# Hybrid block: gated delta rule, latent attention, Strassen MLP and gated embedding

A Trainium2 kernel in Tile, and a series of changes to it. Each change is traced through the code, then its result is given.

The kernel handles 1024 tokens of width 1024 in steps named in `STEPS`; each step asserts that its needs are already done before its instructions are emitted. SBUF is cut into 1024-column slots under the tags `u`, `m`, `g`, `w` and `r`, with `HOMES` choosing the tag, and PSUM into the bank tags `a`, `p`, `c` and `o`, chosen by `TAGS`. Most matrix operands are split into high and low float32r parts, and their products are summed from two or three matmuls in PSUM, while the scalar, vector and GpSimd engines evacuate, split and normalise. The MLP uses seven Strassen-style block products, whose down half runs over the 56 entries of `order` with operands prepared two entries ahead; a gated embedding and the final norm follow. Semaphores and slot releases are generated from the tracked reads and writes of each tile.

## The inputs

The reference program's inputs, by name, type and shape:

~~~text
x: float32 [1, 1024, 1024]
p: float32 [1, 1, 1024, 256]
positions: int32 [1, 1024]
mix_norm_w: float32 [1, 1024]
w_in: float32 [1, 1024, 2480]
conv_w: float32 [1, 4, 1536]
A_log: float32 [1, 8]
dt_bias: float32 [1, 8]
gdn_norm_w: float32 [1, 64]
q_norm_w: float32 [1, 256]
w_q_b: float32 [1, 256, 768]
kv_norm_w: float32 [1, 128]
w_kv_b: float32 [1, 128, 1024]
mla_out_norm_w: float32 [1, 512]
w_out: float32 [1, 1024, 1024]
mlp_norm_w: float32 [1, 1024]
w_up: float32 [1, 1024, 4096]
w_down: float32 [1, 4096, 1024]
w_ple_proj: float32 [1, 256, 1024]
ple_post_norm_w: float32 [1, 1024]
ple_gate_norm_w: float32 [1, 1024]
w_ple_gate: float32 [1, 1024, 1024]
final_norm_w: float32 [1024]
~~~

## The kernel

This version passes the check below. Parts that the changes do not touch are left out, as marked.

~~~python
import math
from contextlib import ExitStack, nullcontext
import numpy as np
import concourse.bass as bass
import concourse.tile as tile
from concourse import mybir
from concourse._compat import with_exitstack
from concourse.masks import make_identity
F32 = mybir.dt.float32
F32R = mybir.dt.float32r
BF16 = mybir.dt.bfloat16
I32 = mybir.dt.int32
AF = mybir.ActivationFunctionType
ALU = mybir.AluOpType
AX = mybir.AxisListType
PSUM = bass.MemoryType.PSUM
DRAM = bass.MemoryType.DRAM
P = 128
T = 1024
NB = T // P
D = 1024
KT = D // P
FF = 4096
H = 8
C = 64
EPS = 1e-6
NEG = -1.0e30
ROPE = 32
SLOTS = {'u': 16, 'm': 8, 'g': 14, 'w': 7, 'r': 3}
BANKS = {'a': 4, 'p': 2, 'c': 1, 'o': 1}
HOMES = {'cst': 'r', 'gtmp': 'm', 'R': 'w', 'E': 'g', 'raw': 'r', 'sq': 'r', 'M': 'm', 'T': 'g', 'tw': 'g', 'W': 'm',
        'Uv': 'g', 'S': 'g', 'zq': 'g', 'ot': 'r', 'A': 'g', 'lat': 'u', 'kp': 'r', 'wpr': 'w', 'wph': 'w', 'qpe':
        'm', 'qpr': 'u', 'rw': 'w', 'qk0': 'm', 'qk1': 'm', 'qk2': 'm', 'qk3': 'm', 'pn': 'g', 'phl': 'w', 'oT': 'w',
        'rb': 'r', 'ple': 'g', 'plr': 'g', 'et': 'g', 'yr': 'g', 'xm': 'g', 'qT': 'g', 'kT': 'm', 'vT': 'g', 'rv':
        'm', 'kb': 'g', 'kd': 'g', 'R2': 'g', 'zq1': 'w', 'pth': 'r', 'V': 'u', 'pn0a': 'g', 'pn0b': 'g', 'mixrow':
        'm', 'yr2': 'w', 'xm7': 'm', 'wv1': 'w', 'wv0r': 'm', 'yr6': 'w', 'pn11': 'u', 'pn93': 'w', 'dump': 'g', 'R3':
        'm', 'c00': 'r', 'xm4': 'g', 'T3': 'g', 'xm6': 'r', 'x1': 'r', 'pn71': 'g', 'raw12': 'w', 'pn92': 'm', 'xm5':
        'g', 'pn6a': 'm', 'raw10': 'm', 'wn2': 'w', 'pn91': 'g', 'pn53': 'm', 'pn113': 'r', 'yr1': 'r', 'xm2': 'u',
        'pn8a': 'r', 'W2': 'g', 'raw7': 'm', 'kl2': 'w', 'h0': 'r', 'raw13': 'm', 'pn133': 'u', 'wp1r': 'r', 'qh6':
        'm', 'x3': 'u', 'x2': 'w',
        'fk': 'g', 'us': 'w', 'ts': 'w', 'dR': 'r', 'wu00': 'g', 'wu01': 'g', 'wuX': 'w', 'T52': 'm', 'T34':
        'm', 'T1u': 'm', 'T67': 'm', 'upC': 'r', 'D52': 'g', 'D1': 'g', 'D67': 'g', 'dA': 'w', 'dB': 'm',
        'b11': 'u', 'b22': 'u', 'b21g': 'g', 'b21m': 'm', 'b12g': 'g', 'b12m': 'm', 'uc2_0': 'u', 'uc2_1':
        'u', 'uc2_2': 'u', 'uc2_3': 'u', 'uc4_0': 'u', 'uc4_1': 'u', 'uc4_2': 'u', 'uc4_3': 'u', 'uc3_0': 'u',
        'uc3_1': 'u', 'uc3_2': 'u', 'uc3_3': 'u', 'uc5_0': 'u', 'uc5_1': 'u', 'uc5_2': 'u', 'uc5_3': 'u',
        'uc1_0': 'g', 'uc1_1': 'g', 'uc1_2': 'g', 'uc1_3': 'g', 'uc6_0': 'g', 'uc6_1': 'g', 'uc6_2': 'g',
        'uc6_3': 'g', 'uc7_0': 'g', 'uc7_1': 'g', 'uc7_2': 'g', 'uc7_3': 'g'}
TAGS = {'pc': 'pp', 'acc_m': 'a', 'pt_x': 'aco', 'pg': 'pp', 'pe': 'aco', 'acc_p': 'aac', 'pt_t': 'po', 'pcu': 'co',
        'pk': 'co', 'pw': 'c', 'px': 'o', 'pwt': 'co', 'put': 'co', 'pgr': 'ppco', 'pds': 'po', 'pq': 'cp', 'pav':
        'co', 'pt_y': 'c', 'pt_c': 'pp', 'pt_kp': 'aap', 'pv': 'ao', 'pv_q': 'p', 'pv_n': 'aap', 'pt_qp': 'p', 'ps_s':
        'aac', 'po_a': 'o', 'pt_p': 'p', 'pt_r': 'c', 'pss': 'co', 'pt_e': 'c', 'pe2': 'co', 'po': 'aac', 'po_o':
        'ac', 'pt_m': 'a', 'acc_u': 'p', 'po_d': 'a', 'pt_g': 'co', 'pgt': 'a', 'pm': 'a', 'um2': 'p', 'um4': 'co', 'um5':
        'a', 'um3': 'a', 'um1': 'a', 'um6': 'p', 'um7': 'co', 'dme': 'a', 'dmo': 'ppco'}
ENGS = {'sum': 'v', 'ul': 'p', 'us': 'p', 'rope': 'v', 'yl': 'p', 'os3': 'p', 'os5': 'p', 'w7': 'p', 'w13': 'p', 'dR2': 'v', 'os1': 'v', 'dR1': 'v',
        'wo': 'p', 'w4': 'p', 'w0': 'p', 'yl6_0': 'v', 'fb2': 'v', 'oe4': 'v', 'w10': 'v', 'oe7': 'p', 'wn': 'v',
        'yl4_1': 'p', 'w14': 'v', 'wv1': 'p', 'oe3': 'v', 'yl6_1': 'p', 'yl3_1': 'v', 'wn2': 'v', 'yl3_0': 'v',
        'yl5_1': 'v', 'wo6': 'p', 'oe5': 'p', 'wn1': 'p', 'yl2_0': 'p', 'ms': 'v', 'dR3': 'v', 'wo5': 'v', 'w6': 'v',
        'wo4': 'v', 'yl2_1': 'p', 'wn3': 'v', 'Sd': 'p', 'fb3': 'p', 'yl1_1': 'v', 'yl7_1': 'v', 'w1': 'v', 'dE': 'v',
        'wn0': 'p', 'ms1': 'p', 'zm': 'v', 'w8': 'v', 'zm12': 'p', 'yl5_0': 'v', 'Sd8': 'v', 'Sd9': 'v', 'Sd12': 'v'}
NGRP = 2
STEPS = """
ldx0 ldm0 start ldx2 ldx1 ldx7 ldx3 ldm1 mixcol ldm2 nx0 nx1 ldm3 ldx5 tx0_3 nx2 nx3 tx0_7 ldx4 tx0_0 tx0_1 tx1_6
tx0_5 tx0_4 columns tx1_7 tx1_1 spm0 spm2 nx5 tx0_2 masks spm3 tx1_0 spm1 tx0_6 tx1_4 nx7 ldx6 tx1_3 tx1_2 tx1_5
misc2 nx4 nx6 tx2_5 misc0 misc1 tx2_0 la00 tx2_2 tx2_1 wl7 tx2_3 misc3 tx2_7 tx2_4 tx2_6 misc6 wl4 misc5 misc4 misc7
gates ip4 cv4 wl5 ssk0_0 ssk0_1 ip5 dec0 dec1 cv5 wl0 ssk1_1 wl6 ip7 ssk1_0 wl1 ip6 cv7 dec3 wl2 ssk3_0 dec2 cv6
ssk2_1 wl10 ssk2_0 gk1 ssk3_1 cvals ip1 rotary cv1 cunit ip0 gk0 cv0 ssq0_0 ssq0_1 uu1 ip2 gk2 uu2 gk3 uu0 uu3 wl3
# ... lines 67 to 87 left out
NQK = 96
def f(ap):
    return ap.bitcast(F32)
# ... lines 91 to 102 left out
def hybrid_block(ctx: ExitStack, tc: tile.TileContext, x, p, positions, mix_norm_w, w_in, conv_w,
                 A_log, dt_bias, gdn_norm_w, q_norm_w, w_q_b, kv_norm_w, w_kv_b, mla_out_norm_w,
                 w_out, mlp_norm_w, w_up, w_down, w_ple_proj, ple_post_norm_w, ple_gate_norm_w,
                 w_ple_gate, final_norm_w, out):
    nc = tc.nc
    x, out, p = x[0], out[0], p[0, 0]
    w_in, conv_w, w_q_b, w_kv_b, w_out = w_in[0], conv_w[0], w_q_b[0], w_kv_b[0], w_out[0]
    w_up, w_down, w_ple_proj, w_ple_gate = w_up[0], w_down[0], w_ple_proj[0], w_ple_gate[0]
    const = ctx.enter_context(tc.tile_pool(name="const", bufs=1))
    slots = ctx.enter_context(tc.tile_pool(name="slots", bufs=1))
    sm = ctx.enter_context(tc.tile_pool(name="sm", bufs=2))
    dr = ctx.enter_context(tc.tile_pool(name="dr", bufs=1, space=DRAM))
    psm = ctx.enter_context(tc.tile_pool(name="psm", bufs=8, space=PSUM))
    def slot(tag, name, dt=F32):
        tag = HOMES.get(name, HOMES.get(tag, tag))
        return slots.tile([P, 1024], dt, tag=tag, name=name, bufs=SLOTS[tag])
    def eng(name):
        return nc.gpsimd if ENGS.get(name, ENGS.get(name.rstrip("0123456789_"), "p")) == "p" else nc.vector
    def pp_(name, i=0):
        tag = TAGS[name][i % len(TAGS[name])]
        return psm.tile([P, 512], F32, tag=tag, name=name, bufs=BANKS[tag])
    def ctile(name, shape, dt=F32):
        return const.tile(shape, dt, name=name)
    def rsqrt_(dst, src, scale, eps=EPS, power=-0.5):
        n = src.shape[-1]
        nc.gpsimd.tensor_scalar(out=dst, in0=src, scalar1=scale, scalar2=eps, op0=ALU.mult, op1=ALU.add)
        e = half_neg if power < 0 else half_pos
        nc.gpsimd.tensor_tensor(out=dst, in0=dst, in1=e[:, :n], op=ALU.pow)
    c_d = dr.tile([T, 416], F32, name="c_d")
    z_d = dr.tile([P, 4, T], F32, name="z_d")
    q_d = dr.tile([P, 4, T], F32, name="q_d")
    a_d = dr.tile([4, P, 1024], F32, name="a_d")
    u_d = dr.tile([4, P, 1024], F32, name="u_d")
    x_d = dr.tile([P, 3, 32, 32], F32, name="x_d")
    y_d = dr.tile([P, 8, T], F32, name="y_d")
    r_d = dr.tile([4, 16, P], F32, name="r_d")
    ep_d = dr.tile([T, D], F32, name="ep_d")
    h_d = dr.tile([NB, P, D], F32, name="h_d")
    i_d = [dr.tile([7, P, 2, 512], F32, name=f"i_d{q}") for q in range(FF // 512)]
    def norm_rows(src, ss_col, rstd_col, n, row, dst, dump=None):
        nc.scalar.activation(out=dst if dump is None else dump, in_=src, func=AF.Square, accum_out=ss_col)
        rsqrt_(rstd_col, ss_col, 1.0 / n)
        nc.vector.scalar_tensor_tensor(out=dst, in0=src, scalar=rstd_col, in1=row,
                                       op0=ALU.mult, op1=ALU.mult)
    def unit_rows(src, ss_col, rstd_col, n, dst, dump=None):
        nc.scalar.activation(out=dst if dump is None else dump, in_=src, func=AF.Square, accum_out=ss_col)
        rsqrt_(rstd_col, ss_col, 1.0 / n)
        nc.vector.tensor_scalar(out=dst, in0=src, scalar1=rstd_col, scalar2=None, op0=ALU.mult)
    def evac_split(src, hi, lo, scale=None):
        if scale is None:
            nc.scalar.copy(out=hi, in_=src)
            nc.vector.tensor_tensor(out=lo, in0=src, in1=f(hi), op=ALU.subtract)
        else:
            nc.scalar.activation(out=hi, in_=src, func=AF.Copy, scale=scale)
            nc.vector.scalar_tensor_tensor(out=lo, in0=src, scalar=scale, in1=f(hi), op0=ALU.mult, op1=ALU.subtract)
    def transpose_split(pt, srcs, hi, lo, scale=None):
        for i, s in enumerate(srcs):
            nc.tensor.transpose(pt[:, i * P:(i + 1) * P], s, ident)
        evac_split(pt[:, :len(srcs) * P], hi, lo, scale)
    def split_w(raw, hi, lo, name):
        nc.scalar.copy(out=hi, in_=raw)
        eng(name).tensor_tensor(out=lo, in0=raw, in1=f(hi), op=ALU.subtract)
    def load_rows(w, r0, name, tags="www"):
        raw = slot(tags[0], name + "r")
        nc.sync.dma_start(out=raw, in_=w[r0:r0 + P])
        hi, lo = slot(tags[1], name + "h", F32R), slot(tags[2], name + "l", F32R)
        split_w(raw, hi, lo, name)
        return hi, lo
    def load_cols(w, c0, name, tags="www"):
        raw = slot(tags[0], name + "r")
        nc.sync.dma_start(out=raw.rearrange("q (k c) -> q k c", k=KT),
                          in_=w[:, c0:c0 + P].rearrange("(k q) c -> q k c", q=P))
        hi, lo = slot(tags[1], name + "h", F32R), slot(tags[2], name + "l", F32R)
# ... lines 176 to 181 left out
    def hl(t):
        return t[:, 0:512], t[:, 512:1024]
# ... lines 184 to 198 left out
    def step(name, *needs):
        def add(fn):
            steps[name] = (needs, fn)
            return fn
        return add
    tl = {}
    def tile_(name, tag, dt=F32):
        if name not in tl:
            tl[name] = slot(tag, name, dt)
        return tl[name]
# ... lines 209 to 219 left out
    kp_d = dr.tile([2 * ROPE, T], F32R, name="kp_d")
    cU = ctile("cU", [P, 2, 1, 32])
    @step("start")
    def _():
        nc.gpsimd.memset(half_neg, -0.5)
        make_identity(nc, ident)
    @step("mixcol", "start")
    def _():
        mr = tile_("mixrow", "g")[0:KT, 0:P]
        nc.scalar.dma_start(out=mr, in_=mix_norm_w[0].rearrange("(k p) -> k p", p=P))
        pm = pp_("pm")
        nc.tensor.transpose(pm[:, 0:KT], mr, ident[0:KT, 0:KT])
        nc.scalar.copy(out=mixc, in_=pm[:, 0:KT])
    @step("masks", "start")
    def _():
        nc.gpsimd.memset(triU, 1.0)
        nc.gpsimd.affine_select(out=triU, in_=triU, compare_op=ALU.is_ge, fill=0.0, base=0,
                                pattern=[[1, P]], channel_multiplier=-1)
        nc.gpsimd.memset(triU[0:C, C:P], 0.0)
        nc.gpsimd.memset(striL, 1.0)
        nc.gpsimd.affine_select(out=striL, in_=striL, compare_op=ALU.is_gt, fill=0.0, base=0,
                                pattern=[[-1, P]], channel_multiplier=1)
        nc.gpsimd.memset(striL[C:P, 0:C], 0.0)
        nc.gpsimd.tensor_copy(out=m2[0:C], in_=triU[0:C, 0:C])
        nc.gpsimd.tensor_copy(out=m2[C:P], in_=triU[C:P, C:P])
        nc.gpsimd.memset(ones, 1.0)
        nc.gpsimd.memset(half_pos, 0.5)
        for pr in range(4):
            nc.gpsimd.memset(sums[pr], 0.0)
        nc.gpsimd.tensor_copy(out=identb, in_=ident)
        nc.gpsimd.memset(cmask, 0.0)
        nc.gpsimd.affine_select(out=cmask, in_=cmask, compare_op=ALU.is_ge, fill=NEG, base=0,
                                pattern=[[-1, P]], channel_multiplier=1)
# ... lines 253 to 257 left out
    def _():
        cols, par1, posi, alrow, dtrow = setup_parts()[:5]
        for i in range(2):
            nc.gpsimd.memset(par1[i], 0.0)
            nc.gpsimd.memset(par1[i][i * C:(i + 1) * C], 1.0)
        nc.gpsimd.memset(cols, 0.0)
        nc.sync.dma_start(out=cols[0:48], in_=conv_w.rearrange("k (m p) -> (k m) p", p=P))
        nc.sync.dma_start(out=cols[48:52], in_=mla_out_norm_w[0].rearrange("(k p) -> k p", p=P))
        for i in range(2):
            nc.sync.dma_start(out=cols[52:53, i * C:(i + 1) * C], in_=gdn_norm_w)
        nc.sync.dma_start(out=cols[64:64 + KT], in_=mlp_norm_w[0].rearrange("(k p) -> k p", p=P))
        nc.sync.dma_start(out=posi.bitcast(I32), in_=positions[0].rearrange("(b p) -> b p", p=P))
        nc.vector.tensor_copy(out=cols[96:96 + NB], in_=posi.bitcast(I32))
        nc.gpsimd.dma_start(out=alrow, in_=A_log[0].partition_broadcast(P))
        nc.gpsimd.dma_start(out=dtrow, in_=dt_bias[0].partition_broadcast(P))
        nc.gpsimd.dma_start(out=cnrow[:, 0:256], in_=q_norm_w[0].partition_broadcast(P))
        nc.gpsimd.dma_start(out=cnrow[:, 256:384], in_=kv_norm_w[0].partition_broadcast(P))
        pc = pp_("pc")
        nc.tensor.transpose(pc[:, :P], cols, ident)
        nc.scalar.copy(out=colT, in_=pc[:, :P])
    def cw(m, k):
        return colT[:, k * 12 + m:k * 12 + m + 1]
# ... lines 280 to 302 left out
    def tok_group(b):
        return next(i for i, (b0, b1) in enumerate(groups) if b0 <= b < b1)
    for b in range(NB):
        @step(f"ldx{b}")
        def _(b=b):
            nc.sync.dma_start(out=tile_(f"x{b}", "g"), in_=x[b * P:(b + 1) * P])
        @step(f"nx{b}", "start", f"ldx{b}")
        def _(b=b):
            xt = tl[f"x{b}"]
            unit_rows(xt, ssx[:, b:b + 1], rsx[:, b:b + 1], D, xt, tile_("dump", "g"))
        @step(f"misc{b}", "columns", *(f"tx{tok_group(b)}_{k}" for k in range(KT)), *(f"spm{kk}" for kk in range(4)))
        def _(b=b):
            misc(b)
    for kk in range(4):
        @step(f"ldm{kk}")
        def _(kk=kk):
            nc.sync.dma_start(out=tile_(f"mwr{kk}", "g")[:, :864].rearrange("q (k c) -> q k c", k=2),
                              in_=w_in[kk * 256:(kk + 1) * 256, 2048:2480].rearrange("(k q) c -> q k c", q=P))
        @step(f"spm{kk}", f"ldm{kk}")
        def _(kk=kk):
            misc_split(kk)
# ... lines 324 to 326 left out
            def _(b0=b0, b1=b1, k=k):
                g = b0 // 4
                uT[k, g] = tile_(f"uT{k}_{g}", "u", F32R)
                ts = slice((b0 % 4) * P, (b0 % 4) * P + (b1 - b0) * P)
                transpose_split(pp_("pt_x", k), [tl[f"x{b}"][:, k * P:(k + 1) * P] for b in range(b0, b1)],
                                *(t[:, ts] for t in hl(uT[k, g])), mixc[:, k:k + 1])
    def gt(name):
        return ctile(name, [P, 4, 2, 2, 4])
    def fl(t):
        return t.rearrange("q a e b r -> q (a e b r)")
    def at(t, b):
        return t[:, b // 2, :, b % 2, :].rearrange("q e r -> q r e")
# ... lines 339 to 390 left out
    def decay(bp):
        R = slot("R", f"R{bp}")
# ... lines 393 to 404 left out
    def _():
        rt = setup_parts()[6]
        r_a, r_n = (rt[:, i * 128:(i + 1) * 128].rearrange("q (b i) -> q b i", i=16) for i in range(2))
        inv = np.float32(10000.0) ** (-np.arange(0, ROPE, 2, dtype=np.float32) / np.float32(ROPE))
        for i in range(16):
            nc.vector.tensor_scalar(out=r_a[:, :, i], in0=colT[:, 96:96 + NB], scalar1=float(inv[i]), scalar2=None,
                                    op0=ALU.mult)
        MAGIC = 1.5 * 2.0 ** 23
        for mult in (4096.0, 1.0):
            nc.vector.tensor_scalar(out=r_n, in0=r_a, scalar1=1.0 / (2.0 * math.pi * mult), scalar2=None, op0=ALU.mult)
            nc.vector.tensor_scalar(out=r_n, in0=r_n, scalar1=MAGIC, scalar2=None, op0=ALU.add)
            nc.vector.tensor_scalar(out=r_n, in0=r_n, scalar1=MAGIC, scalar2=None, op0=ALU.subtract)
            for part in two_pi_parts(mult, 11, 4):
                nc.vector.scalar_tensor_tensor(out=r_a, in0=r_n, scalar=-part, in1=r_a, op0=ALU.mult, op1=ALU.add)
        LIM = 3.1415925
        nc.vector.tensor_scalar(out=r_a, in0=r_a, scalar1=LIM, scalar2=-LIM, op0=ALU.min, op1=ALU.max)
        nc.scalar.activation(out=sin_t, in_=r_a, func=AF.Sin)
        nc.vector.tensor_scalar(out=r_n, in0=r_a, scalar1=-1.0, scalar2=None, op0=ALU.mult)
        nc.vector.tensor_tensor(out=r_a, in0=r_a, in1=r_n, op=ALU.max)
        nc.vector.tensor_scalar(out=r_a, in0=r_a, scalar1=-1.0, scalar2=0.5 * math.pi, op0=ALU.mult, op1=ALU.add)
        nc.scalar.activation(out=cos_t, in_=r_a, func=AF.Sin)
# ... lines 426 to 428 left out
    for m in range(16):
        @step(f"wl{m}")
        def _(m=m):
            wq_[m] = load_cols(w_in, m * P if m < 12 else 1536 + (m - 12) * P, f"w{m}")
        @step(f"ip{m}", f"wl{m}", "columns", *(f"tx{g}_{k}" for g in range(len(groups)) for k in range(KT)))
        def _(m=m):
            hi, lo = wq_[m]
            acc = [pp_("acc_p") for _ in range(2)]
            channel_out(acc, hi, lo, uT)
            raw = slot("raw", f"raw{m}")
            for g in range(2):
                hs = slice(g * 512, (g + 1) * 512)
                if m >= 12:
                    nc.scalar.activation(out=raw[:, hs], in_=acc[g], func=AF.Silu)
                else:
                    nc.scalar.copy(out=raw[:, hs], in_=acc[g])
            tl[f"raw{m}"] = raw
        @step(f"cv{m}", f"ip{m}")
        def _(m=m):
            raw = tl[f"raw{m}"]
            if m >= 12:
                eng(f"zm{m}").tensor_scalar(out=raw, in0=raw, scalar1=colT[:, 52:53], scalar2=None, op0=ALU.mult)
                nc.sync.dma_start(out=z_d[:, m - 12], in_=raw)
                return
            cv = tile_(pname[m], pname[m][:2])
            nc.vector.tensor_scalar(out=cv, in0=raw, scalar1=cw(m, 3), scalar2=None, op0=ALU.mult)
            for s in (1, 2, 3):
                nc.vector.scalar_tensor_tensor(out=cv[:, s:], in0=raw[:, :1024 - s], scalar=cw(m, 3 - s),
                                               in1=cv[:, s:], op0=ALU.mult, op1=ALU.add)
            nc.scalar.activation(out=cv, in_=cv, func=AF.Silu)
# ... lines 459 to 464 left out
    def sumsq(name, pr, ss, g):
        sq = tile_("sq" + name, "sq")
        pt = four_blocks(tl[name], g)
        nc.scalar.activation(out=sq[:, g * 512:(g + 1) * 512], in_=pt, func=AF.Square)
# ... lines 469 to 476 left out
            def _(pr=pr, g=g):
                sumsq(kT[pr], pr, ss_k, g)
            @step(f"ssq{pr}_{g}", f"cv{pr}", "start")
            def _(pr=pr, g=g):
                sumsq(qT[pr], pr, ss_q, g)
    @step("cvals", "gates", *(f"ssk{pr}_{g}" for pr in range(4) for g in range(2)))
    def _():
        nc.vector.tensor_scalar(out=c_t, in0=ss_k, scalar1=EPS, scalar2=None, op0=ALU.add)
        nc.vector.reciprocal(out=c_t, in_=c_t)
        nc.vector.tensor_tensor(out=c_t, in0=c_t, in1=beta, op=ALU.mult)
        rsqrt_(fl(cnk), fl(ss_k), 1.0, power=0.5)
        nc.vector.tensor_tensor(out=cnk, in0=c_t, in1=cnk, op=ALU.mult)
        nc.vector.tensor_tensor(out=ceG, in0=c_t, in1=eG, op=ALU.mult)
        nc.vector.tensor_scalar(out=negc, in0=c_t, scalar1=-1.0, scalar2=None, op0=ALU.mult)
    @step("cunit", "cvals")
    def _():
        cUf = cU.rearrange("u d a i -> u (d a i)")
        pcu = pp_("pcu")
        nc.tensor.transpose(pcu[0:64, 0:P], fl(c_t), ident)
        for i in range(2):
            nc.vector.tensor_copy(out=cUf[i * 64:(i + 1) * 64], in_=pcu[0:64, i * C:(i + 1) * C])
    @step("rq8", "masks", *(f"ssq{pr}_{g}" for pr in range(4) for g in range(2)))
    def _():
        rsqrt_(fl(rq8), fl(ss_q), 1.0)
        nc.vector.tensor_scalar(out=rq8, in0=rq8, scalar1=0.125, scalar2=None, op0=ALU.mult)
    def gram(bp, rhs, dst, e_):
        pk = [pp_("pk", i) for i in range(2)]
        for bb in range(2):
            for h in range(H):
                pr, hp = h // 2, h % 2
                rows = slice(hp * C, (hp + 1) * C)
                for par in range(2):
                    ts = slice((2 * bp + bb) * P + par * C, (2 * bp + bb) * P + (par + 1) * C)
                    nc.tensor.matmul(pk[hp][par * C:(par + 1) * C, (bb * 4 + pr) * C:(bb * 4 + pr + 1) * C],
                                     tl[kT[pr]][rows, ts], tl[rhs[pr]][rows, ts], start=True, stop=True)
        for hp in range(2):
            hs = slice(hp * 512, (hp + 1) * 512)
            nc.vector.tensor_tensor(out=dst[:, hs], in0=pk[hp], in1=e_[:, hs], op=ALU.mult)
    def ux(n):
        t = tile_(n, "g")
        return t, t.rearrange("u (j i) -> u j i", i=32)
    udv = u_d.rearrange("b (e j) (u i) -> b e j u i", e=2, i=C)
    for bp in range(4):
        @step(f"dec{bp}", "gates")
        def _(bp=bp):
            decay(bp)
        @step(f"gk{bp}", f"dec{bp}", *(f"cv{4 + pr}" for pr in range(4)))
        def _(bp=bp):
            u = slot("M", f"M{bp}")
            gram(bp, kT, u, tl[f"E{bp}"])
            nc.sync.dma_start(out=u_d[bp], in_=u)
        @step(f"uu{bp}", f"gk{bp}")
        def _(bp=bp):
            for par in range(2):
                u0 = par * 64 + bp * 16
                for d in range(2):
                    js = slice(d * 32, (d + 1) * 32)
                    nc.sync.dma_start(out=ux(f"UU{d}")[1][u0:u0 + 16],
                                      in_=udv[bp, par, js, :, js].rearrange("j u i -> u j i"))
        @step(f"ga{bp}", f"gk{bp}", *(f"cv{pr}" for pr in range(4)))
        def _(bp=bp):
            gram(bp, qT, tl[f"E{bp}"], tl[f"E{bp}"])
            nc.sync.dma_start(out=a_d[bp], in_=tl[f"E{bp}"])
    for pr in range(4):
        @step(f"qout{pr}", f"cv{pr}")
        def _(pr=pr):
            nc.sync.dma_start(out=q_d[:, pr], in_=tl[qT[pr]])
    two = [nc.vector, nc.gpsimd]
    @step("sub", "cunit", *(f"uu{bp}" for bp in range(4)))
    def _():
        for d in range(2):
            (U_, Uv_), (X_, _x) = ux(f"UU{d}"), ux(f"X{d}")
            nc.vector.tensor_tensor(out=Uv_, in0=Uv_, in1=cU[:, d].to_broadcast([P, 32, 32]), op=ALU.mult)
            nc.scalar.mul(out=X_, in_=U_, mul=-1.0)
            two[d].memset(X_[:, 0:1024:33], 1.0)
        tile_("sub_t", "g")
    def substitute(j):
        w = 31 - j
        for d in range(2):
            Uv_, Xv_ = ux(f"UU{d}")[1], ux(f"X{d}")[1]
            tv = tl["sub_t"][:, d * 256:d * 256 + j * w].rearrange("u (r i) -> u r i", r=j)
            two[d].tensor_tensor(out=tv, in0=Xv_[:, 0:j, j:j + 1].to_broadcast([P, j, w]),
                                 in1=Uv_[:, j:j + 1, j + 1:32].to_broadcast([P, j, w]), op=ALU.mult)
            two[d].tensor_tensor(out=Xv_[:, 0:j, j + 1:32], in0=Xv_[:, 0:j, j + 1:32], in1=tv, op=ALU.subtract)
    for i in range(10):
        @step(f"sub{i}", "sub" if i == 0 else f"sub{i - 1}")
        def _(i=i):
            for j in range(1 + 3 * i, 4 + 3 * i):
                substitute(j)
    @step("xout", "sub9")
    def _():
        for d in range(2):
            nc.sync.dma_start(out=x_d[:, d], in_=tl[f"X{d}"])
        nc.vector.tensor_copy(out=ux("UU0")[1], in_=ux("X0")[1].rearrange("u r i -> u i r"))
        nc.sync.dma_start(out=x_d[:, 2], in_=tl["UU0"])
    def scaled_tokens(pt, g, pr, dst, sc):
        for i in range(2):
            bp = 2 * g + i
            dv = tile_(f"{dst}{bp}", dst).rearrange("q (b r h d) -> q b r h d", b=2, r=4, h=2)[:, :, pr]
            for bb in range(2):
                nc.vector.tensor_tensor(
                    out=dv[:, bb], in0=pt[:, (2 * i + bb) * P:(2 * i + bb + 1) * P].rearrange("q (h d) -> q h d", h=2),
                    in1=sc[:, bp, :, bb, pr].unsqueeze(2).to_broadcast([P, 2, C]), op=ALU.mult)
    for pr in range(4):
        for g in range(2):
            @step(f"rv{pr}_{g}", "cvals", f"cv{8 + pr}")
            def _(pr=pr, g=g):
                scaled_tokens(four_blocks(tl[vT[pr]], g), g, pr, "rv", cnk)
            @step(f"kbd{pr}_{g}", "cvals", f"cv{4 + pr}")
            def _(pr=pr, g=g):
                pt = four_blocks(tl[kT[pr]], g)
                scaled_tokens(pt, g, pr, "kb", ceG)
                scaled_tokens(pt, g, pr, "kd", eD)
    W, Uv = {}, {}
    def t_parts(bp):
        t_, tw = tile_(f"T{bp}", "T"), tile_(f"tw{bp}", "tw")
        return (t_.rearrange("q (u i) -> q u i", i=C), tw[:, 0:512].rearrange("q (u i) -> q u i", i=32),
                tw[:, 512:1024].rearrange("q (u i) -> q u i", i=32))
    def t_load(bp):
        uv, t11, _w = t_parts(bp)
        udb = u_d[bp].rearrange("q (u i) -> q u i", i=C)
        for par in range(2):
# ... lines 599 to 602 left out
            for d in range(2):
                nc.sync.dma_start(out=uv[r0 + d * 32:r0 + d * 32 + 32, :, d * 32:(d + 1) * 32],
                                  in_=x_d[u0:u0 + 16, d].rearrange("u j i -> j u i"))
            nc.sync.dma_start(out=t11[r0:r0 + 32], in_=x_d[u0:u0 + 16, 2].rearrange("u j i -> j u i"))
    def t_merge1(bp):
        uv, t11, wt = t_parts(bp)
# ... lines 609 to 615 left out
        for par in range(2):
            rs = slice(par * C + 32, par * C + 64)
            nc.vector.tensor_tensor(out=wt[rs], in0=pwv[rs],
                                    in1=fl(negc)[rs, bp * 16:(bp + 1) * 16].unsqueeze(2).to_broadcast([32, 16, 32]),
                                    op=ALU.mult)
    def t_merge2(bp):
# ... lines 622 to 632 left out
    def make_w(bp):
        tv = tl[f"T{bp}"].rearrange("q (e b r i) -> q e b r i", e=2, b=2, r=4)
        kbv = tl[f"kb{bp}"].rearrange("q (b r e d) -> q b r e d", b=2, r=4, e=2)
        w_ = slot("W", f"W{bp}")
# ... lines 637 to 670 left out
    def scan_chunk(t):
# ... lines 672 to 674 left out
        S = states[t]
        rows = slice(par * C, (par + 1) * C)
        more = t + 1 < 2 * NB
        if more:
            Sn = tile_(f"S{t // 4}", "S")[:, (t % 4) * 256:(t % 4 + 1) * 256].rearrange("q (r d) -> q r d", r=4)
            states.append(Sn)
            Sd = sm.tile([P, 4, C], F32, tag="Sd", name="Sd")
# ... lines 682 to 721 left out
    def out_a(b):
# ... lines 723 to 751 left out
        so = sm.tile([P, 4, H], F32, tag="so", name="so", bufs=3)
# ... lines 753 to 773 left out
    cT = {}
    def rope(dst, src, b0, nb, nh, w, en=nc.vector):
        wv = w[:, :nb * nh * 16].rearrange("q (b h d) -> q b h d", b=nb, h=nh)
        sh = [P, nb, nh, 16]
# ... lines 778 to 802 left out
    def _():
        krs, rw = setup_parts()[6:8]
        kr = krs.rearrange("q (b h d) -> q b h d", b=NB, h=1)
        rope(kr, kpe.unsqueeze(2), 0, NB, 1, rw)
        kp = tile_("kp", "kp", F32R)
        for g in range(2):
            pt = pp_("pt_kp")
            for i in range(4):
                nc.tensor.transpose(pt[0:ROPE, i * P:(i + 1) * P], kr[:, 4 * g + i, 0], ident)
            gs = slice(g * 512, (g + 1) * 512)
            nc.scalar.copy(out=kp[0:ROPE, gs], in_=pt[0:ROPE])
            nc.vector.tensor_tensor(out=kp[ROPE:2 * ROPE, gs], in0=pt[0:ROPE], in1=f(kp[0:ROPE, gs]), op=ALU.subtract)
        nc.gpsimd.dma_start(out=kp_d, in_=kp[0:2 * ROPE])
# ... lines 816 to 853 left out
    def value_w(v):
        wt_["v", v] = load_part([wkv3[:, 4 * v:4 * v + 4, C:2 * C]], f"wv{v}")
    @step("wpe")
    def _():
        wt_["pe"] = load_part([w_[:, :, C:NQK] for w_ in wq3], "wpe")
# ... lines 859 to 867 left out
    SC = float(np.float32(NQK) ** np.float32(-0.5))
# ... lines 869 to 871 left out
    def qk_tile(n, part, hh):
        return tile_(f"{n}{part}{hh}", f"qk{hh // 2}", F32R)
# ... lines 874 to 896 left out
    def pn_view(u, i):
        if u % 2 == 0:
            o_, n = ((0, 128), (128, 256), (384, 384), (0, 512))[i]
            return tile_(f"pn{u}" + "aaab"[i], "pn")[:, o_:o_ + n]
        return tile_(f"pn{u}{i}", "pn")[:, :(5 + i) * P]
    def scores_block(u, i):
        hh, qb = u // 2, 4 * (u % 2) + i
# ... lines 904 to 909 left out
        st = sm.tile([P, 4], F32, tag="stat", name="stat", bufs=8)
        ps = [pp_("ps_s")[:, :w] for _ in range(nch)]
        for c in range(nch):
# ... lines 913 to 915 left out
            nc.tensor.matmul(ps[c], qh[0:NQK, qs], kl[0:NQK, ks], start=False, stop=False)
            nc.tensor.matmul(ps[c], ql[0:NQK, qs], kh[0:NQK, ks], start=False, stop=not last)
            if last:
                nc.tensor.matmul(ps[c][:, w - P:w], identb, cmask, start=False, stop=True)
# ... lines 920 to 924 left out
        col = (hh % 2) * NB + qb
        for c in range(nch):
            nc.scalar.activation(out=pn[:, c * w:(c + 1) * w], in_=ps[c], func=AF.Exp, bias=nm,
                                 accum_out=sums[hh // 2][:, c, col:col + 1])
    po_ = {}
    def values_part(u, kb):
        hh, g = u // 2, u % 2
        nkb = 4 * g + 4
        if kb == 0:
            po_[u] = pp_("po_a")
        po = po_[u]
        i0 = max(0, kb - 4 * g)
        pt = pp_("pt_p")
        for i in range(i0, 4):
            nc.tensor.transpose(pt[:, i * P:(i + 1) * P], pn_view(u, i)[:, kb * P:(kb + 1) * P], ident)
        cs = slice(i0 * P, 512)
        ph, pl = hl(slot("phl", "phl", F32R))
        evac_split(pt[:, cs], ph[:, cs], pl[:, cs])
        vt = V[hh // 4, kb][:, hh % 4 * P:(hh % 4 + 1) * P]
        nc.tensor.matmul(po[:, cs], vt, ph[:, cs], start=(kb == 0), stop=False)
        nc.tensor.matmul(po[:, cs], vt, pl[:, cs], start=False, stop=(kb == nkb - 1))
    def values_end(u):
        hh, g, po = u // 2, u % 2, po_[u]
        e = hh % 2
        rows = slice(e * C, (e + 1) * C)
        oth = slice((1 - e) * C, (2 - e) * C)
        ov = tile_(f"oT{hh // 2}", "oT")[rows, g * 512:(g + 1) * 512]
        nc.scalar.copy(out=ov, in_=po[oth])
        nc.vector.tensor_tensor(out=ov, in0=po[rows], in1=ov, op=ALU.add)
    def finish_a(pr):
        s2 = sums[pr]
        sm_ = s2[:, 0]
        nc.vector.tensor_tensor(out=sm_, in0=s2[:, 0], in1=s2[:, 1], op=ALU.add)
        nc.vector.reciprocal(out=sm_, in_=sm_)
        pr_ = pp_("pt_r")
        nc.tensor.transpose(pr_[0:16, 0:P], sm_, ident)
        rs_ = sm.tile([16, P], F32, tag="rs_", name="rs_", bufs=1)
        nc.scalar.copy(out=rs_, in_=pr_[0:16, 0:P])
        nc.sync.dma_start(out=r_d[pr], in_=rs_)
        rb = tile_(f"rb{pr}", "rb")
        for e in range(2):
            nc.sync.dma_start(out=rb[e * C:(e + 1) * C],
                              in_=r_d[pr, e * NB:(e + 1) * NB].rearrange("a n -> (a n)").partition_broadcast(C))
    def finish_b(pr):
        oT, rb = tl[f"oT{pr}"], tl[f"rb{pr}"]
        eng(f"fb{pr}").tensor_tensor(out=oT, in0=oT, in1=rb, op=ALU.mult)
        nc.sync.dma_start(out=y_d[:, 4 + pr], in_=oT)
        nc.scalar.activation(out=rb, in_=oT, func=AF.Square)
        pss = pp_("pss")
        for b in range(NB):
            nc.tensor.matmul(pss[:, b:b + 1], rb[:, b * P:(b + 1) * P], ones, start=True, stop=True)
        if pr == 0:
            nc.vector.tensor_copy(out=ssy, in_=pss[:, 0:NB])
        else:
            nc.vector.tensor_tensor(out=ssy, in0=pss[:, 0:NB], in1=ssy, op=ALU.add)
    for pr in range(4):
        step(f"wn{pr}")(lambda pr=pr: head_w(pr))
# ... lines 982 to 990 left out
    for u in range(16):
        pr, hh, g = u // 4, u // 2, u % 2
        for i in range(4):
            step(f"s{u}_{i}", "masks", f"kp{hh}", f"qn{pr}_{g}", f"ro{pr}_{g}", *(f"kn{pr}_{j}" for j in range(g + 1)))(
                lambda u=u, i=i: scores_block(u, i))
        for kb in range(4 * g + 4):
            step(f"v{u}_{kb}", *(f"s{u}_{i}" for i in range(4)), f"v{'bc'[hh // 4]}{kb}", *([f"v{u}_{kb - 1}"] if kb else []),
                 *([f"ve{u - 1}"] if u and not kb else []))(lambda u=u, kb=kb: values_part(u, kb))
        step(f"ve{u}", f"v{u}_{4 * g + 3}")(lambda u=u: values_end(u))
    ple = {}
    @step("plew")
    def _():
        ple["row"] = slot("ple", "rowp")
        nc.gpsimd.dma_start(out=ple["row"], in_=ple_post_norm_w[0].partition_broadcast(P))
        ple["w"] = [load_rows(w_ple_proj, k * P, f"wp{k}", ("plr", "ple", "ple")) for k in range(2)]
# ... lines 1006 to 1010 left out
    def ple_out(b):
# ... lines 1012 to 1015 left out
        ss = sm.tile([P, 4], F32, tag="se", name="se", bufs=2)
# ... lines 1017 to 1072 left out
    uc, fk = {}, {}
    def split_sum(t, s_, name="sum"):
        nc.scalar.copy(out=t[:, 0:512], in_=s_)
        eng(name).tensor_tensor(out=t[:, 512:1024], in0=s_, in1=f(t[:, 0:512]), op=ALU.subtract)
    def uc_split(i, k, s_, name="sum"):
        uc[i, k] = slot("uc", f"uc{i}_{k}", F32R)
        split_sum(uc[i, k], s_, name)
# ... lines 1080 to 1112 left out
    def _():
        rsqrt_(rsy, ssy, 1.0 / 512)
# ... lines 1115 to 1126 left out
    NP_ = FF // 256
# ... lines 1128 to 1135 left out
    def up_operands(pr):
        X, Y = wu.pop(pr)
# ... lines 1138 to 1170 left out
    def up_pair(pr, ops):
# ... lines 1172 to 1214 left out
        D67 = slot("D67", "D67")
        tt(out=D67[:, 0:512], in0=c12, in1=c11, op=ALU.subtract)
        put(6, D67[:, 0:512])
        tt(out=D67[:, 512:1024], in0=c21, in1=c22, op=ALU.subtract)
        put(7, D67[:, 512:1024])
    step("wu0")(lambda: get_up(0))
# ... lines 1221 to 1223 left out
    def _():
        uops[0] = up_operands(0)
    for name in STEPS.split():
        needs, fn = steps[name]
        assert name not in done and done.issuperset(needs), (name, [n for n in needs if n not in done])
        fn()
        done.add(name)
    assert len(done) == len(steps), set(steps) - done
    bw = {}
    def get_dn(ij, q):
        if (ij, q) not in bw:
            i, j = ij // 10 - 1, ij % 10 - 1
            bw[ij, q] = slot(f"b{ij}", f"b{ij}{'g' if q < 6 else 'm'}")
# ... lines 1237 to 1239 left out
        return bw[ij, q]
    down = {2: (None, 11, None), 4: (ALU.subtract, 21, 11), 1: (ALU.add, 11, 22), 7: (ALU.add, 21, 22),
            5: (None, 22, None), 3: (ALU.subtract, 12, 22), 6: (ALU.add, 11, 12)}
    goes = {2: ((1, 0, 1), (1, 1, -1)), 4: ((0, 0, 1), (1, 0, 1)), 1: ((0, 0, 1), (1, 1, 1)), 7: ((0, 0, 1),),
            5: ((0, 0, -1), (0, 1, 1)), 3: ((0, 1, 1), (1, 1, 1)), 6: ((1, 1, 1),)}
    def down_operands(i, q):
        raw, al, ah = slot("dR", "dar"), slot("dA", "dal", F32R), slot("dA", "dah", F32R)
        with tc.issue_after(sent[-1]) if sent else nullcontext():
            d_ = nc.sync.dma_start(out=raw.rearrange("c (p n) -> c p n", p=2), in_=i_d[q][i - 1])
            s_ = get_dn(down[i][1], q)
            s2 = get_dn(down[i][2], q) if down[i][2] else None
        sent.append(d_.ins)
        nc.scalar.copy(out=ah, in_=raw)
        nc.vector.tensor_tensor(out=al, in0=raw, in1=f(ah), op=ALU.subtract)
        bl, bh = slot("dB", "dbl", F32R), slot("dB", "dbh", F32R)
        if s2 is not None:
            raw = slot("dR", "dbs")
            nc.vector.tensor_tensor(out=raw, in0=s_, in1=s2, op=down[i][0])
            s_ = raw
        nc.scalar.copy(out=bh, in_=s_)
        nc.vector.tensor_tensor(out=bl, in0=s_, in1=f(bh), op=ALU.subtract)
        return ah, al, bh, bl
    sent = []
    NQ = NP_ // 2
    order = [(i, q) for i in (2, 4, 1, 7, 5, 3, 6) for q in range(NQ)]
    for pr in range(NP_):
        get_up(pr + 2)
        if pr + 1 < NP_:
            uops[pr + 1] = up_operands(pr + 1)
        if pr == NP_ - 1:
            pend = [down_operands(*order[n]) for n in range(2)]
        up_pair(pr, uops[pr])
    banks = {}
    for n, (i, q) in enumerate(order):
        if n + 2 < len(order):
            pend.append(down_operands(*order[n + 2]))
        if 2 <= n < 6:
            for b in (2 * n - 4, 2 * n - 3):
                h[b] = slot("g", f"hb{b}")
                with tc.issue_after(sent[-1]):
                    nc.sync.dma_start(out=h[b], in_=h_d[b])
        ah, al, bh, bl = pend.pop(0)
        if q == 0:
            odd = (2, 4, 1, 7, 5, 3, 6).index(i) % 2
            banks = [pp_("dmo" if odd else "dme", j) for j in range(4)]
        for p_ in range(2):
            rs = slice(p_ * 512, (p_ + 1) * 512)
            for tb in range(4):
                ts = slice(p_ * 512 + tb * P, p_ * 512 + (tb + 1) * P)
                three(banks[tb], ah[:, ts], al[:, ts], bh[:, rs], bl[:, rs], q == 0 and p_ == 0,
                      q == NQ - 1 and p_ == 1)
        if q == NQ - 1:
            for tb in range(4):
                for th, oh, sign in goes[i]:
                    hv = h[4 * th + tb][:, oh * 512:(oh + 1) * 512]
                    nc.vector.tensor_tensor(out=hv, in0=hv, in1=banks[tb], op=ALU.add if sign > 0 else ALU.subtract)
    stg = ctile("stg", [P, NB, 4])
    rowg, rowf = slot("u", "rowg"), slot("u", "rowf")
    nc.gpsimd.dma_start(out=rowg, in_=ple_gate_norm_w[0].partition_broadcast(P))
    nc.gpsimd.dma_start(out=rowf, in_=final_norm_w.partition_broadcast(P))
    wg = [load_rows(w_ple_gate, k * P, f"wg{k}", "wuu" if k < 7 else "wmm") for k in range(KT)]
    def gate_in(b):
        xt = slot("g", "xg")
        norm_rows(h[b], stg[:, b, 0:1], stg[:, b, 1:2], D, rowg, xt)
        gh, gl = slot("g", "gh", F32R), slot("g", "gl", F32R)
        for k2 in range(2):
            ks = slice(k2 * 512, (k2 + 1) * 512)
            transpose_split(pp_("pt_g", k2), [xt[:, (4 * k2 + i) * P:(4 * k2 + i + 1) * P] for i in range(4)],
                            gh[:, ks], gl[:, ks])
        return gh, gl
    stz = ctile("stz", [P, 4])
    gin = {0: gate_in(0)}
    for b in range(NB):
# ... lines 1313 to 1320 left out
        hb = h[b]
        for i, (c0, n) in enumerate(((0, 512), (512, 256), (768, 256)) if last else ((0, 512), (512, 512))):
            hs = slice(c0, c0 + n)
            pgt = pp_("pgt")[:, :n]
            for k in range(KT):
                ks = slice(k * P, (k + 1) * P)
                three(pgt, gh[:, ks], gl[:, ks], wg[k][0][:, hs], wg[k][1][:, hs], k == 0, k == KT - 1)
            nc.scalar.activation(out=sg[:, hs], in_=pgt, func=AF.Sigmoid)
            nc.vector.tensor_tensor(out=et[:, hs], in0=et[:, hs], in1=sg[:, hs], op=ALU.mult)
            nc.vector.tensor_tensor(out=hb[:, hs], in0=hb[:, hs], in1=et[:, hs], op=ALU.add)
            if last:
                nc.scalar.activation(out=sg[:, hs], in_=hb[:, hs], func=AF.Square, accum_out=stz[:, i:i + 1])
                nc.vector.tensor_tensor(out=hb[:, hs], in0=hb[:, hs], in1=rowf[:, hs], op=ALU.mult)
                nc.gpsimd.tensor_scalar(out=stz[:, 3:4], in0=stz[:, i:i + 1], scalar1=1.0 / D,
                                        scalar2=stz[:, 3:4] if i else EPS, op0=ALU.mult, op1=ALU.add)
        if not last:
            norm_rows(hb, stg[:, b, 2:3], stg[:, b, 3:4], D, rowf, sg)
            nc.sync.dma_start(out=out[bs], in_=sg)
    nc.gpsimd.tensor_tensor(out=stz[:, 3:4], in0=stz[:, 3:4], in1=half_neg[:, 0:1], op=ALU.pow)
    nc.scalar.activation(out=sg[:, 0:512], in_=hb[:, 0:512], func=AF.Copy, scale=stz[:, 3:4])
    nc.scalar.dma_start(out=out[bs, 0:512], in_=sg[:, 0:512])
    nc.vector.tensor_scalar(out=sg[:, 512:1024], in0=hb[:, 512:1024], scalar1=stz[:, 3:4], scalar2=None, op0=ALU.mult)
    nc.sync.dma_start(out=out[bs, 512:1024], in_=sg[:, 512:1024])
_INS = ['x', 'p', 'positions', 'mix_norm_w', 'w_in', 'conv_w', 'A_log', 'dt_bias', 'gdn_norm_w', 'q_norm_w',
        'w_q_b', 'kv_norm_w', 'w_kv_b', 'mla_out_norm_w', 'w_out', 'mlp_norm_w', 'w_up', 'w_down', 'w_ple_proj',
        'ple_post_norm_w', 'ple_gate_norm_w', 'w_ple_gate', 'final_norm_w']
_OUTS = [((1, 1024, 1024), 'float32')]
def kernel(**inputs):
    import numpy as _np
    import concourse.bacc as _bacc
    import concourse.tile as _tile
    from concourse import mybir as _mybir
    from concourse.bass_utils import run_bass_kernel_spmd as _run
    nc = _bacc.Bacc("TRN2", target_bir_lowering=False, num_devices=1)
    arrays, args = {}, []
    for name in _INS:
        a = _np.ascontiguousarray(inputs[name])
        arrays[f"in_{name}"] = a
        args.append(nc.dram_tensor(f"in_{name}", a.shape, _mybir.dt.from_np(a.dtype), kind="ExternalInput").ap())
    for i, (shape, dtype) in enumerate(_OUTS):
        dt = _mybir.dt.from_np(_np.dtype(dtype))
        args.append(nc.dram_tensor(f"out_{i}", shape, dt, kind="ExternalOutput").ap())
    with _tile.TileContext(nc, schedule_with_timeline_sim=True) as tc:
# ... lines 1364 to 1367 left out
~~~

## The check

Each version is built for the chip and then run in the instruction-level simulator with its race detector on. The run must end, and the outputs must be finite and agree with the reference within bounds. A version can fail by a data race (a PSUM bank conflict among them), a semaphore race, a deadlock, NaN or inf, wrong values, a read of memory that it has not written, or a refusal by the build. The simulator fills memory that was never written with NaN and refuses most reads of bytes that still belong to an earlier tile. Tile gives a tile its slot at its first write; tiles of one tag take their slots in the order in which the code first writes them, while other ready work may be reordered; a deadlock over slots is found when the kernel is built.

## Change 1, to the kernel above

~~~diff
--- before.py
+++ after.py
@@ -51,7 +51,7 @@
         'aac', 'po_a': 'o', 'pt_p': 'p', 'pt_r': 'c', 'pss': 'co', 'pt_e': 'c', 'pe2': 'co', 'po': 'aac', 'po_o':
         'ac', 'pt_m': 'a', 'acc_u': 'p', 'po_d': 'a', 'pt_g': 'co', 'pgt': 'a', 'pm': 'a', 'um2': 'p', 'um4': 'co', 'um5':
         'a', 'um3': 'a', 'um1': 'a', 'um6': 'p', 'um7': 'co', 'dme': 'a', 'dmo': 'ppco'}
-ENGS = {'sum': 'v', 'ul': 'p', 'us': 'p', 'rope': 'v', 'yl': 'p', 'os3': 'p', 'os5': 'p', 'w7': 'p', 'w13': 'p', 'dR2': 'v', 'os1': 'v', 'dR1': 'v',
+ENGS = {'sum': 'v', 'w9': 'v', 'w11': 'v', 'w12': 'v', 'w13': 'v', 'w15': 'v', 'ul': 'p', 'us': 'p', 'rope': 'v', 'yl': 'p', 'os3': 'p', 'os5': 'p', 'w7': 'p', 'dR2': 'v', 'os1': 'v', 'dR1': 'v',
         'wo': 'p', 'w4': 'p', 'w0': 'p', 'yl6_0': 'v', 'fb2': 'v', 'oe4': 'v', 'w10': 'v', 'oe7': 'p', 'wn': 'v',
         'yl4_1': 'p', 'w14': 'v', 'wv1': 'p', 'oe3': 'v', 'yl6_1': 'p', 'yl3_1': 'v', 'wn2': 'v', 'yl3_0': 'v',
         'yl5_1': 'v', 'wo6': 'p', 'oe5': 'p', 'wn1': 'p', 'yl2_0': 'p', 'ms': 'v', 'dR3': 'v', 'wo5': 'v', 'w6': 'v',
@@ -541,23 +541,22 @@
         @step(f"qout{pr}", f"cv{pr}")
         def _(pr=pr):
             nc.sync.dma_start(out=q_d[:, pr], in_=tl[qT[pr]])
-    two = [nc.vector, nc.gpsimd]
     @step("sub", "cunit", *(f"uu{bp}" for bp in range(4)))
     def _():
         for d in range(2):
             (U_, Uv_), (X_, _x) = ux(f"UU{d}"), ux(f"X{d}")
             nc.vector.tensor_tensor(out=Uv_, in0=Uv_, in1=cU[:, d].to_broadcast([P, 32, 32]), op=ALU.mult)
             nc.scalar.mul(out=X_, in_=U_, mul=-1.0)
-            two[d].memset(X_[:, 0:1024:33], 1.0)
+            nc.gpsimd.memset(X_[:, 0:1024:33], 1.0)
         tile_("sub_t", "g")
     def substitute(j):
         w = 31 - j
         for d in range(2):
             Uv_, Xv_ = ux(f"UU{d}")[1], ux(f"X{d}")[1]
             tv = tl["sub_t"][:, d * 256:d * 256 + j * w].rearrange("u (r i) -> u r i", r=j)
-            two[d].tensor_tensor(out=tv, in0=Xv_[:, 0:j, j:j + 1].to_broadcast([P, j, w]),
+            nc.vector.tensor_tensor(out=tv, in0=Xv_[:, 0:j, j:j + 1].to_broadcast([P, j, w]),
                                  in1=Uv_[:, j:j + 1, j + 1:32].to_broadcast([P, j, w]), op=ALU.mult)
-            two[d].tensor_tensor(out=Xv_[:, 0:j, j + 1:32], in0=Xv_[:, 0:j, j + 1:32], in1=tv, op=ALU.subtract)
+            nc.vector.tensor_tensor(out=Xv_[:, 0:j, j + 1:32], in0=Xv_[:, 0:j, j + 1:32], in1=tv, op=ALU.subtract)
     for i in range(10):
         @step(f"sub{i}", "sub" if i == 0 else f"sub{i - 1}")
         def _(i=i):
@@ -1269,8 +1268,16 @@
         if pr == NP_ - 1:
             pend = [down_operands(*order[n]) for n in range(2)]
         up_pair(pr, uops[pr])
+    wg = {}
     banks = {}
     for n, (i, q) in enumerate(order):
+        if n == 42:
+            rowg, rowf = slot("u", "rowg"), slot("u", "rowf")
+            nc.gpsimd.dma_start(out=rowg, in_=ple_gate_norm_w[0].partition_broadcast(P))
+            nc.gpsimd.dma_start(out=rowf, in_=final_norm_w.partition_broadcast(P))
+        if n in (44, 47, 49, 51, 53):
+            k = len(wg)
+            wg[k] = load_rows(w_ple_gate, k * P, f"wg{k}", "uuu")
         if n + 2 < len(order):
             pend.append(down_operands(*order[n + 2]))
         if 2 <= n < 6:
@@ -1294,10 +1301,8 @@
                     hv = h[4 * th + tb][:, oh * 512:(oh + 1) * 512]
                     nc.vector.tensor_tensor(out=hv, in0=hv, in1=banks[tb], op=ALU.add if sign > 0 else ALU.subtract)
     stg = ctile("stg", [P, NB, 4])
-    rowg, rowf = slot("u", "rowg"), slot("u", "rowf")
-    nc.gpsimd.dma_start(out=rowg, in_=ple_gate_norm_w[0].partition_broadcast(P))
-    nc.gpsimd.dma_start(out=rowf, in_=final_norm_w.partition_broadcast(P))
-    wg = [load_rows(w_ple_gate, k * P, f"wg{k}", "wuu" if k < 7 else "wmm") for k in range(KT)]
+    for k in range(5, KT):
+        wg[k] = load_rows(w_ple_gate, k * P, f"wg{k}", "wuu" if k < 7 else "wmm")
     def gate_in(b):
         xt = slot("g", "xg")
         norm_rows(h[b], stg[:, b, 0:1], stg[:, b, 1:2], D, rowg, xt)
~~~

The change runs both halves of the substitution and more weight splits on the vector engine, and moves the loads of `rowg`, `rowf` and the first five `wg` pairs from after the down loop into it. Two things are to be checked: whether the `u` slots these loads need can be released by `b22` and `b11` readers already issued, and whether nothing else in the kernel reads the removed list `two`.

`NQ` is 8, so `order` has 56 entries, and eight `b11` and eight `b22` tiles fill the 16 `u` slots. `down_operands` runs two entries ahead; it reads `b22` last in entries 40 to 47 and `b11` last in 48 to 55. At `n == 42` entries up to 43 are issued, so four `b22` tiles have had their last reader, and `rowg` and `rowf` take two. At 44, 47, 49, 51 and 53 the finished `b` tiles number 6, 9, 11, 13 and 15.

Each `load_rows` keeps two tiles, and its raw tile ends with `split_w`. The five loads therefore need 5, 7, 9, 11 and 13 slots, raw included. No `b11` or `b22` tile is first written after entry 23, so none queues behind them. After the loop `wg5` and `wg6` bring the standing tiles to 2 + 14 = 16.

In the printed lines the list `two` was indexed by the memset in `sub` and twice in `substitute`. All three now name `nc.gpsimd` or `nc.vector`, on SBUF tiles, and the halves of `sub_t` start 256 apart against at most 15 × 16 = 240 columns.

Verdict: it passes the check.

Result: the version passed the check.

## Change 2, to the kernel above

~~~diff
--- before.py
+++ after.py
@@ -51,7 +51,7 @@
         'aac', 'po_a': 'o', 'pt_p': 'p', 'pt_r': 'c', 'pss': 'co', 'pt_e': 'c', 'pe2': 'co', 'po': 'aac', 'po_o':
         'ac', 'pt_m': 'a', 'acc_u': 'p', 'po_d': 'a', 'pt_g': 'co', 'pgt': 'a', 'pm': 'a', 'um2': 'p', 'um4': 'co', 'um5':
         'a', 'um3': 'a', 'um1': 'a', 'um6': 'p', 'um7': 'co', 'dme': 'a', 'dmo': 'ppco'}
-ENGS = {'sum': 'v', 'ul': 'p', 'us': 'p', 'rope': 'v', 'yl': 'p', 'os3': 'p', 'os5': 'p', 'w7': 'p', 'w13': 'p', 'dR2': 'v', 'os1': 'v', 'dR1': 'v',
+ENGS = {'sum': 'v', 'w9': 'v', 'w11': 'v', 'w12': 'v', 'w13': 'v', 'w15': 'v', 'ul': 'p', 'us': 'p', 'rope': 'v', 'yl': 'p', 'os3': 'p', 'os5': 'p', 'w7': 'p', 'dR2': 'v', 'os1': 'v', 'dR1': 'v',
         'wo': 'p', 'w4': 'p', 'w0': 'p', 'yl6_0': 'v', 'fb2': 'v', 'oe4': 'v', 'w10': 'v', 'oe7': 'p', 'wn': 'v',
         'yl4_1': 'p', 'w14': 'v', 'wv1': 'p', 'oe3': 'v', 'yl6_1': 'p', 'yl3_1': 'v', 'wn2': 'v', 'yl3_0': 'v',
         'yl5_1': 'v', 'wo6': 'p', 'oe5': 'p', 'wn1': 'p', 'yl2_0': 'p', 'ms': 'v', 'dR3': 'v', 'wo5': 'v', 'w6': 'v',
@@ -541,23 +541,22 @@
         @step(f"qout{pr}", f"cv{pr}")
         def _(pr=pr):
             nc.sync.dma_start(out=q_d[:, pr], in_=tl[qT[pr]])
-    two = [nc.vector, nc.gpsimd]
     @step("sub", "cunit", *(f"uu{bp}" for bp in range(4)))
     def _():
         for d in range(2):
             (U_, Uv_), (X_, _x) = ux(f"UU{d}"), ux(f"X{d}")
             nc.vector.tensor_tensor(out=Uv_, in0=Uv_, in1=cU[:, d].to_broadcast([P, 32, 32]), op=ALU.mult)
             nc.scalar.mul(out=X_, in_=U_, mul=-1.0)
-            two[d].memset(X_[:, 0:1024:33], 1.0)
+            nc.gpsimd.memset(X_[:, 0:1024:33], 1.0)
         tile_("sub_t", "g")
     def substitute(j):
         w = 31 - j
         for d in range(2):
             Uv_, Xv_ = ux(f"UU{d}")[1], ux(f"X{d}")[1]
             tv = tl["sub_t"][:, d * 256:d * 256 + j * w].rearrange("u (r i) -> u r i", r=j)
-            two[d].tensor_tensor(out=tv, in0=Xv_[:, 0:j, j:j + 1].to_broadcast([P, j, w]),
+            nc.vector.tensor_tensor(out=tv, in0=Xv_[:, 0:j, j:j + 1].to_broadcast([P, j, w]),
                                  in1=Uv_[:, j:j + 1, j + 1:32].to_broadcast([P, j, w]), op=ALU.mult)
-            two[d].tensor_tensor(out=Xv_[:, 0:j, j + 1:32], in0=Xv_[:, 0:j, j + 1:32], in1=tv, op=ALU.subtract)
+            nc.vector.tensor_tensor(out=Xv_[:, 0:j, j + 1:32], in0=Xv_[:, 0:j, j + 1:32], in1=tv, op=ALU.subtract)
     for i in range(10):
         @step(f"sub{i}", "sub" if i == 0 else f"sub{i - 1}")
         def _(i=i):
~~~

The change runs both halves of the substitution on the vector engine, puts both diagonal memsets on GpSimd, deletes the list `two`, and assigns several more weight splits to the vector engine. Two things are to be checked: whether no remaining line of the kernel reads `two`, and whether each diagonal memset of `X_` lands after `nc.scalar.mul` and before the first `substitute` reads it.

`two` served three printed lines: the memset in `sub`, and the multiply and subtract in `substitute`. The diff rewrites these as `nc.gpsimd.memset` and two `nc.vector.tensor_tensor` calls, so none of them looks the name up. Their operands are SBUF tiles starting at partition 0. Each half of `sub_t` starts at `d * 256` and uses at most 15 × 16 = 240 columns. The new `ENGS` entries only change which engine `eng` returns, and the removed `'w13': 'p'` gives way to `'w13': 'v'`.

`nc.scalar.mul` writes all 1024 columns of `X_`; the memset then writes columns 0, 33, up to 1023, which are the 32 diagonal places. Both write one tile, so the tracked write-after-write makes GpSimd wait for the scalar engine. `substitute(j)` touches rows 0 to j-1 of columns j and above j, which leaves the diagonal out. Its accesses to `X` still follow the scalar write by their own dependency. The diagonal is read in `xout`, by the DMAs and the `tensor_copy`, which are ordered after the memset on the same tile.

Verdict: it passes the check.

Result: the version passed the check.

## Change 3, to the kernel above

~~~diff
--- before.py
+++ after.py
@@ -1269,8 +1269,16 @@
         if pr == NP_ - 1:
             pend = [down_operands(*order[n]) for n in range(2)]
         up_pair(pr, uops[pr])
+    wg = {}
     banks = {}
     for n, (i, q) in enumerate(order):
+        if n == 42:
+            rowg, rowf = slot("u", "rowg"), slot("u", "rowf")
+            nc.gpsimd.dma_start(out=rowg, in_=ple_gate_norm_w[0].partition_broadcast(P))
+            nc.gpsimd.dma_start(out=rowf, in_=final_norm_w.partition_broadcast(P))
+        if n in (44, 47, 49, 51, 53):
+            k = len(wg)
+            wg[k] = load_rows(w_ple_gate, k * P, f"wg{k}", "uuu")
         if n + 2 < len(order):
             pend.append(down_operands(*order[n + 2]))
         if 2 <= n < 6:
~~~

The change adds loads of `rowg`, `rowf` and five `wg` pairs inside the down loop, and leaves the existing loads of the same names after the loop in place. Two things are to be checked: whether the added tiles find `u` slots while `b11` and `b22` are in use, and whether their slots are released for the later set, which rebinds `rowg`, `rowf` and `wg`.

`order` has 56 entries, and eight `b11` with eight `b22` tiles fill the 16 `u` slots. `down_operands`, two entries ahead, reads `b22` last in entries 40 to 47 and `b11` last in 48 to 55. At `n == 42` four `b22` tiles have had their last reader, against two tiles wanted. At 44, 47, 49, 51 and 53 the finished `b` tiles number 6, 9, 11, 13 and 15. Even if the `hi` and `lo` tiles stayed, with each raw tile ending at `split_w`, 5, 7, 9, 11 and 13 slots would do.

The first `rowg` and `rowf` have a DMA write and no reader, since `gate_in` is called after both names are rebound. Each first `wg` pair is last touched by the `tensor_tensor` in `split_w`. All these tiles end with accesses already issued inside the loop.

The later set is first written behind them and waits for those releases. It wants 2 + 7 × 2 = 16 `u` tiles, with raw tiles in `w` and the eighth pair in `m`, and the last `b11` reader is entry 55. `gate_in` and the gate loop use the rebound objects.

Verdict: it passes the check.

Result: the version passed the check.
